# A change to a kernel

A Trainium2 kernel in Tile for eight cores. Each change is traced through the code before it is run; then its result is given, and at the end why.

## The inputs

From the reference program:

~~~python
D_MODEL = 1024
BATCH = 1
SEQ = 1024
DEPTH = 1
SSM_EXPAND = 2
SSM_D_INNER = SSM_EXPAND * D_MODEL
SSM_HEAD_DIM = 64
SSM_HEADS = SSM_D_INNER // SSM_HEAD_DIM
SSM_GROUPS = 4
SSM_HEADS_PER_GROUP = SSM_HEADS // SSM_GROUPS
SSM_D_STATE = 128
SSM_CONV = 4
SSM_CHUNK = 128
SSM_BC_DIM = SSM_GROUPS * SSM_D_STATE
SSM_CONV_DIM = SSM_D_INNER + 2 * SSM_BC_DIM
SSM_NORM_GROUP = SSM_D_INNER // SSM_GROUPS
SSM_DT_MIN = 0.001
SSM_DT_MAX = 0.1
LRU_WIDTH = 1280
LRU_BLOCKS = 10
LRU_BLOCK = LRU_WIDTH // LRU_BLOCKS
LRU_CONV = 4
LRU_C = 8.0
FFN_HIDDEN = -(-8 * D_MODEL // (3 * 256)) * 256
RMS_EPS = 1e-6
N_GATES = 2 * D_MODEL
IN_PROJ_DIM = N_GATES + SSM_D_INNER + SSM_CONV_DIM + SSM_HEADS + 2 * LRU_WIDTH
IN_SPLITS = (
    N_GATES,
    N_GATES + SSM_D_INNER,
    N_GATES + SSM_D_INNER + SSM_CONV_DIM,
    N_GATES + SSM_D_INNER + SSM_CONV_DIM + SSM_HEADS,
    N_GATES + SSM_D_INNER + SSM_CONV_DIM + SSM_HEADS + LRU_WIDTH,
)
~~~

The reference program's inputs, by name, type and shape, before any split over the cores:

~~~text
x: bfloat16 [1, 1024, 1024]
norm1_w: bfloat16 [1, 1024]
w_in: bfloat16 [1, 1024, 9760]
b_branch_gate: bfloat16 [1, 2048]
ssm_conv_w: bfloat16 [1, 4, 3072]
ssm_conv_b: bfloat16 [1, 3072]
ssm_dt_bias: bfloat16 [1, 32]
ssm_a_log: bfloat16 [1, 32]
ssm_d: bfloat16 [1, 32]
ssm_norm_w: bfloat16 [1, 2048]
w_out_ssm: bfloat16 [1, 2048, 1024]
lru_conv_w: bfloat16 [1, 4, 1280]
lru_conv_b: bfloat16 [1, 1280]
lru_w_r: bfloat16 [1, 10, 128, 128]
lru_b_r: bfloat16 [1, 1280]
lru_w_i: bfloat16 [1, 10, 128, 128]
lru_b_i: bfloat16 [1, 1280]
lru_lambda: bfloat16 [1, 1280]
w_out_lru: bfloat16 [1, 1280, 1024]
w_out: bfloat16 [1, 1024, 1024]
norm2_w: bfloat16 [1, 1024]
w_ffn_in: bfloat16 [1, 1024, 5632]
w_ffn_out: bfloat16 [1, 2816, 1024]
norm_f_w: bfloat16 [1024]
~~~

## The kernel

This version passes the check below. Lines that stand in the diff are not repeated here, as marked.

~~~python
from concourse import mybir
import concourse.bass as bass
from concourse.kernels.custom_comms.mesh import (
# ... lines 4 to 9 stand in the diff
BF = mybir.dt.bfloat16
F32 = mybir.dt.float32
EPS = 1e-6
GROUPS = [list(range(8))]
KB = 1024
def input_shard_spec():
    return {}
def kernel(tc, ins, outs):
    nc = tc.nc
    pid = nc.partition_id()
    with tc.sbuf_pool(name="cst", bufs=1) as cst_p, tc.sbuf_pool(name="mem", bufs=1) as mem, \
            tc.psum_pool(name="psb", bufs=3) as psb_p, tc.psum_pool(name="pss", bufs=2) as pss_p:
        with tc.manual_schedule(engines={ET.PE, ET.Activation, ET.DVE, ET.SP}):
            body(tc, nc, pid, ins, outs, cst_p, mem, psb_p, pss_p)
def body(tc, nc, pid, ins, outs, cst_p, mem, psb_p, pss_p):
    grp = pid // 2
    quad = pid // 4
    out = outs[0]
    V, S, G, T, SY = nc.vector, nc.scalar, nc.gpsimd, nc.tensor, nc.sync
    def big(name):
        return psb_p.tile([128, 1024], F32, name=name, tag="big")
    def sm(shape, dt, name):
        return pss_p.tile(shape, dt, name=name, tag="sm")
    def at(off_kb, shape, dt, name):
# ... lines 34 to 75 stand in the diff
    ident_f = cst([128, 128], F32, "ident_f")
    G.affine_select(out=ident_f[:], in_=ones_f[:], pattern=[[-1, 128]], compare_op=ALU.is_equal,
                    fill=0.0, base=0, channel_multiplier=1)
# ... lines 79 to 97 stand in the diff
    ni2 = cst([128, 32], BF, "ni2")
    V.tensor_scalar(ni2[:], i2[:], -1.0, None, op0=ALU.mult)
    ones = cst([128, 128], BF, "ones")
# ... lines 101 to 196 stand in the diff
    V.tensor_tensor(x1[:], pdt[:], dtb[:].unsqueeze(1).to_broadcast([128, 8, 4]), op=ALU.add)
    V.tensor_scalar(e1[:], x1[:], -1.0, None, op0=ALU.mult)
# ... lines 199 to 219 stand in the diff
    V.tensor_tensor(hl[:, 32:64], csb[:, 0, :], hl[:, 0:32], op=ALU.subtract)
    dec = cst([128, 32], F32, "dec")
    V.tensor_tensor(dec[:], csb[:, 1, :], csb[:, 0, :], op=ALU.subtract)
# ... lines 223 to 260 stand in the diff
    zs = at(162, [128, 2, 1024], BF, "zs")
    cbm = at(166, [128, 1024], BF, "cbm")
    bt = at(168, [128, 8, 128], BF, "bt")
# ... lines 264 to 295 stand in the diff
        pe = big("pe")
        for c in range(8):
            j = 4 * c + h
            sl = slice(128 * c, 128 * c + 128)
            T.matmul(pe[:, sl], i2[:, j:j + 1].to_broadcast([128, 128]), csr[:], start=True, stop=True)
        pl = big("pl")
        for c in range(8):
            j = 4 * c + h
            sl = slice(128 * c, 128 * c + 128)
            T.matmul(pl[:, sl], i2[:, j:j + 1].to_broadcast([128, 128]), csr[:], start=True, stop=False)
            T.matmul(pl[:, sl], csr[:], ni2[:, j:j + 1].to_broadcast([128, 128]), start=False, stop=False)
# ... lines 307 to 313 stand in the diff
        for c in range(4):
            for q in range(2):
                T.transpose(pxt[:, c, 128 * q:128 * q + 128], xs[:, q, 128 * (4 * g + c):128 * (4 * g + c) + 128], ident[:])
        pv = pxt[:].rearrange("p c (h e) -> p (c h) e", h=4)
        gs = slice(4 * g, 4 * g + 4)
        for dst, sc in ((xde, dtd), (xdt, dt)):
# ... lines 320 to 332 stand in the diff
            T.matmul(p_[:, 128 * c:128 * c + 128], bt[:, c, :], xde[:, c, 128 * q:128 * q + 128], start=True, stop=True)
        return p_
    def recur(q, p_):
        V.tensor_copy(st[:, 1, 128 * q:128 * q + 128], p_[:, 0:128])
        for c in range(1, 7):
            for hh in range(2):
                h = 2 * q + hh
# ... lines 340 to 354 stand in the diff
    rcvL = at(12, [128, 8, 2, 128], BF, "rcvL")
    sndG = at(16, [128, 8, 2, 128], BF, "sndG")
    rcvG = at(20, [128, 8, 2, 128], BF, "rcvG")
    def a2a(rcv, snd):
        tile_mesh_alltoall_device(tc, rcv[:].rearrange("p r a t -> p r (a t)"), snd[:].rearrange("p r a t -> p r (a t)"),
                                  replica_groups=GROUPS)
    def lru_gates(b):
        pg = []
        for m in range(2):
            p_ = big("pri")
            for hf in range(2):
                T.matmul(p_[:, 512 * hf:512 * hf + 512], wr[:, 2 * b + m, :], us[b][:, 512 * hf:512 * hf + 512], start=True, stop=True)
            pg.append(p_)
        thr = at(116, [128, 1024], F32, "thr%d" % b)
# ... lines 369 to 376 stand in the diff
    def lru_v(b, thi, tt, aa):
        v = at([128, 100][b], [128, 1024], F32, "v%d" % b)
        V.tensor_tensor(v[:], aa[:], aa[:], op=ALU.mult)
        V.scalar_tensor_tensor(v[:], v[:], 1.0, tt[:], op0=ALU.add, op1=ALU.mult)
        V.scalar_tensor_tensor(thi[:], thi[:], 1.0, us[b][:], op0=ALU.add, op1=ALU.mult)
        return v
    def ydiag(q):
        py = big("py")
        for c in range(8):
            sl = slice(128 * c, 128 * c + 128)
            for hh in range(2):
                h = 2 * q + hh
                T.matmul(py[64 * hh:64 * hh + 64, sl], xdt[:, c, 64 * h:64 * h + 64], Lh[h][:, sl],
                         start=True, stop=(c == 0))
            if c > 0:
                for hh in range(2):
                    h = 2 * q + hh
                    T.matmul(py[64 * hh:64 * hh + 64, sl], st[:, c, 64 * h:64 * h + 64], Eh[h][:, sl],
                             start=False, stop=True)
# ... lines 396 to 418 stand in the diff
        thi, tt, aa = g
        V.tensor_tensor(thi[:], thi[:], sq[:], op=ALU.mult)
# ... lines 421 to 432 stand in the diff
    wfo = ins["w_ffn_out"][0].rearrange("(k p) n -> p k n", p=128)
    slots = [154 + 4 * i for i in range(7)] + [116 + 4 * i for i in range(5)] + [76 + 4 * i for i in range(10)] + \
        [56 + 4 * i for i in range(5)] + [24 + 4 * i for i in range(8)]
    fw, fo = [], []
    n = 0
    for j in range(11):
        a = at(slots[n], [128, 8, 256], BF, "fwg%d" % j)
        SY.dma_start(out=a[:], in_=wfi[:, :, 256 * j:256 * j + 256])
        b = at(slots[n + 1], [128, 8, 256], BF, "fwu%d" % j)
        SY.dma_start(out=b[:], in_=wfi[:, :, 2816 + 256 * j:2816 + 256 * j + 256])
        c = at(slots[n + 2], [128, 2, 1024], BF, "fwo%d" % j)
        SY.dma_start(out=c[:], in_=wfo[:, 2 * j:2 * j + 2, :])
# ... lines 445 to 464 stand in the diff
    ossm = big("ossm")
    for t in range(8):
        for k in range(16):
            T.matmul(ossm[:, 128 * t:128 * t + 128], ws[:, k, 128 * t:128 * t + 128], yw[:, k, :], start=(k == 0), stop=(k == 15))
    t2 = at(194, [128, 8, 128], BF, "t2")
    V.scalar_tensor_tensor(t2[:], rcvG[:, :, 0, :], 1.0, ossm[:].rearrange("p (t k) -> p t k", t=8), op0=ALU.add, op1=ALU.mult)
    olru = big("olru")
    lr_src = [(i, 0) for i in range(8)] + [(0, 1), (4, 1)]
    for t in range(8):
        for k in range(10):
            rr, aa = lr_src[k]
            T.matmul(olru[:, 128 * t:128 * t + 128], wl[:, k, 128 * t:128 * t + 128], rcvL[:, rr, aa, :], start=(k == 0), stop=(k == 9))
    t1 = at(8, [128, 8, 128], BF, "t1")
    ph = big("ph")
    for hf in range(2):
        ts_ = slice(4 * hf, 4 * hf + 4)
        V.scalar_tensor_tensor(t1[:, ts_, :], rcvG[:, ts_, 1, :], 1.0, olru[:, 512 * hf:512 * hf + 512].rearrange("p (t k) -> p t k", t=4),
                               op0=ALU.add, op1=ALU.mult)
        V.tensor_tensor(t2[:, ts_, :], t2[:, ts_, :], t1[:, ts_, :], op=ALU.add)
    for k in range(8):
        for hf in range(2):
            T.matmul(ph[:, 512 * hf:512 * hf + 512], t2[:, k, :], wo[:, k, 512 * hf:512 * hf + 512], start=(k == 0), stop=(k == 7))
    h1 = at(0, [128, 1024], F32, "h1")
    hn = at(8, [128, 1024], BF, "hn")
    hnT = at(10, [128, 8, 128], BF, "hnT")
    h2 = at(16, [128, 1024], F32, "h2")
    ob = at(22, [128, 1024], BF, "ob")
    def rms(src, junk, name):
        s_ = cst([128, 2], F32, name + "s")
        for hf in range(2):
            S.activation(junk[:, 512 * hf:512 * hf + 512], src[:, 512 * hf:512 * hf + 512], AF.Square, accum_out=s_[:, hf:hf + 1])
        m_ = cst([128, 1], F32, name + "m")
        V.tensor_tensor(m_[:], s_[:, 0:1], s_[:, 1:2], op=ALU.add)
        V.tensor_scalar(m_[:], m_[:], 1.0 / 1024, EPS, op0=ALU.mult, op1=ALU.add)
        r_ = cst([128, 1], F32, name + "r")
        G.tensor_tensor(r_[:], m_[:], nhalf[:, 0:1], op=ALU.pow)
        return r_
    for hf in range(2):
        hs = slice(512 * hf, 512 * hf + 512)
        V.scalar_tensor_tensor(h1[:, hs], ph[:, hs], 0.5, xown[:, hs], op0=ALU.mult, op1=ALU.add)
    r2 = rms(h1, hn, "n2")
    V.tensor_scalar(hn[:], h1[:], r2[:], None, op0=ALU.mult)
    pT = sm([128, 8, 128], BF, "pT2")
    for k in range(8):
        T.transpose(pT[:, k, :], hn[:, 128 * k:128 * k + 128], ident[:])
    V.tensor_tensor(hnT[:], pT[:], scol[:, 16:24].unsqueeze(2).to_broadcast([128, 8, 128]), op=ALU.mult)
    po = big("po")
    acts = [None] * 11
    def ffn_in(j):
        pf = sm([128, 4, 128], F32, "pf")
        for m in range(4):
            wt = fw[j][m // 2]
            for k in range(8):
                T.matmul(pf[:, m, :], wt[:, k, 128 * (m % 2):128 * (m % 2) + 128], hnT[:, k, :], start=(k == 0), stop=(k == 7))
        sg = at(20 + 0.5 * (j % 2), [128, 2, 128], BF, "sg")
        S.activation(sg[:], pf[:, 0:2, :], AF.Silu)
        ac = at(21 + 0.5 * (j % 2), [128, 2, 128], BF, "ac")
        V.tensor_tensor(ac[:], sg[:], pf[:, 2:4, :], op=ALU.mult)
        acts[j] = ac
    def ffn_out(j):
        for m in range(2):
            for hf in range(2):
                T.matmul(po[:, 512 * hf:512 * hf + 512], acts[j][:, m, :], fo[j][:, m, 512 * hf:512 * hf + 512],
                         start=(j == 0 and m == 0), stop=(j == 10 and m == 1))
    ffn_in(0)
    for j in range(1, 11):
        ffn_in(j)
        ffn_out(j - 1)
    ffn_out(10)
    for hf in range(2):
        hs = slice(512 * hf, 512 * hf + 512)
        V.tensor_tensor(h2[:, hs], po[:, hs], h1[:, hs], op=ALU.add)
# ... lines 537 to 541 stand in the diff
~~~

## The check

Each version is built for the chip and then run in the instruction-level simulator with its race detector on. The run must end, and the outputs must be finite and agree with the reference within bounds. A version can fail by a data race, a semaphore race, a deadlock, NaN or inf, wrong values, a read of memory that it has not written, or a refusal by the build. The simulator fills memory that was never written with NaN and refuses most reads of bytes that still belong to an earlier tile. Tile gives a tile its slot at its first write; tiles of one tag take their slots in the order in which the code first writes them, while other ready work may be reordered; a deadlock over slots is found when the kernel is built.

## Change 1, to the kernel above

~~~diff
--- before.py
+++ after.py
@@ -4,6 +4,8 @@
     tile_mesh_allgather_device,
     tile_mesh_alltoall_device,
 )
+from concourse.libnrt import PhysicalAddress, logical_to_physical_core_id
+from concourse.replica_groups import get_dma_mask_from_physical
 AF = mybir.ActivationFunctionType
 ALU = mybir.AluOpType
 ET = mybir.EngineType
@@ -34,42 +36,25 @@
         return mem.tile(shape, dt, name=name, offset=int(off_kb * KB))
     def cst(shape, dt, name):
         return cst_p.tile(shape, dt, name=name)
+    xown = cst([128, 1024], BF, "xown")
+    SY.dma_start(out=xown[:], in_=ins["x"][0, bass.ds(pid * 128, 128), :])
     srow = cst([32, 128], BF, "srow")
     SY.dma_start(out=srow[24:32, :], in_=ins["norm1_w"][0].rearrange("(r c) -> r c", c=128))
-    x = ins["x"][0].rearrange("(t p) d -> t p d", p=128)
-    xi = []
-    for i in range(8):
-        t = at(116 + 2 * i, [128, 1024], BF, "xi%d" % i)
-        SY.dma_start(out=t[:], in_=x[i])
-        xi.append(t)
     wv = ins["w_in"][0].rearrange("(k p) n -> p k n", p=128)
     wdt = cst([128, 8, 4], BF, "wdt")
-    def load_w(kb, off, n, name):
-        w = at(kb, [128, 8, n], BF, name)
+    def load_w(w, off, n):
         SY.dma_start(out=w[:], in_=wv[:, :, bass.ds(off, n)])
-        return w
     lx_o = [pid * 128, quad * 128 + 1024]
-    wB = load_w(92, grp * 128 + 6144, 128, "wB")
+    wB = at(92, [128, 8, 128], BF, "wB")
+    wC = at(94, [128, 8, 128], BF, "wC")
+    wX = at(96, [128, 8, 256], BF, "wX")
+    wZ = at(100, [128, 8, 256], BF, "wZ")
+    wLX = [at(104 + 2 * b, [128, 8, 128], BF, "wLX%d" % b) for b in range(2)]
+    wLY = [at(108 + 2 * b, [128, 8, 128], BF, "wLY%d" % b) for b in range(2)]
+    wG = [at(112 + 2 * b, [128, 8, 128], BF, "wG%d" % b) for b in range(2)]
+    load_w(wB, grp * 128 + 6144, 128)
     SY.dma_start(out=wdt[:], in_=wv[:, :, bass.ds(pid * 4 + 7168, 4)])
-    wC = load_w(94, grp * 128 + 6656, 128, "wC")
-    wX = load_w(96, pid * 256 + 4096, 256, "wX")
-    wZ = load_w(100, pid * 256 + 2048, 256, "wZ")
-    wLX = [load_w(104 + 2 * b, lx_o[b] + 7200, 128, "wLX%d" % b) for b in range(2)]
-    wr = cst([128, 4, 128], BF, "wr")
-    for b in range(2):
-        row = pid if b == 0 else quad + 8
-        for m, nm in enumerate(("lru_w_r", "lru_w_i")):
-            SY.dma_start(out=wr[:, 2 * b + m, :], in_=ins[nm][0, bass.ds(row, 1)].rearrange("h i j -> i (h j)"))
-    wLY = [load_w(108 + 2 * b, lx_o[b] + 8480, 128, "wLY%d" % b) for b in range(2)]
-    wG = [load_w(112 + 2 * b, pid * 128 + 1024 * b, 128, "wG%d" % b) for b in range(2)]
-    ws = at(24, [128, 16, 1024], BF, "ws")
-    wl = at(56, [128, 10, 1024], BF, "wl")
-    wsv = ins["w_out_ssm"][0].rearrange("(k p) n -> p k n", p=128)
-    for i in range(2):
-        SY.dma_start(out=ws[:, 8 * i:8 * i + 8], in_=wsv[:, 8 * i:8 * i + 8])
-    xown = cst([128, 1024], BF, "xown")
-    SY.dma_start(out=xown[:], in_=ins["x"][0, bass.ds(pid * 128, 128), :])
-    SY.dma_start(out=wl[:], in_=ins["w_out_lru"][0].rearrange("(k p) n -> p k n", p=128))
+    load_w(wC, grp * 128 + 6656, 128)
     S.preload_act_table_set("natural_log_exp_and_others")
     ones_f = cst([128, 128], F32, "ones_f")
     V.memset(ones_f[:], 1.0)
@@ -79,19 +64,94 @@
     tri_f = cst([128, 128], F32, "tri_f")
     G.affine_select(out=tri_f[:], in_=ones_f[:], pattern=[[1, 128]], compare_op=ALU.is_ge,
                     fill=0.0, base=0, channel_multiplier=-1)
+    prow = cst([128, 128], BF, "prow")
+    V.memset(prow[:], 0.0)
     eps_c = cst([128, 1], F32, "eps_c")
     V.memset(eps_c[:], EPS)
     nhalf = cst([128, 4], F32, "nhalf")
     V.memset(nhalf[:], -0.5)
-    prow = cst([64, 128], BF, "prow")
-    V.memset(prow[:], 0.0)
+    ident = cst([128, 128], BF, "ident")
+    V.tensor_copy(ident[:], ident_f[:])
+    cw, cb = ins["ssm_conv_w"][0], ins["ssm_conv_b"]
+    lw = ins["lru_conv_w"][0]
+    for q in range(2):
+        S.dma_start(out=prow[4 * q:4 * q + 4, :], in_=cw[:, bass.ds(pid * 256 + 128 * q, 128)])
+    for q in range(2):
+        S.dma_start(out=prow[8 + 4 * q:12 + 4 * q, :], in_=cw[:, bass.ds(grp * 128 + 2048 + 512 * q, 128)])
+    hs = at(116, [128, 8, 128], BF, "hs")
+    jk = at(118, [128, 1024], BF, "jk")
+    ss = cst([128, 2], F32, "ss")
+    rs = cst([128, 1], F32, "rs")
+    S.activation(jk[:, 0:512], xown[:, 0:512], AF.Square, accum_out=ss[:, 0:1])
+    V.scalar_tensor_tensor(jk[:, 512:1024], xown[:, 512:1024], 1.0, xown[:, 512:1024], op0=ALU.mult, op1=ALU.mult,
+                           accum_out=ss[:, 1:2])
+    V.tensor_tensor(rs[:], ss[:, 0:1], ss[:, 1:2], op=ALU.add)
+    S.activation(rs[:], rs[:], AF.Ln, scale=1.0 / 1024, bias=eps_c[:])
+    S.activation(rs[:], rs[:], AF.Exp, scale=-0.5)
+    pt2 = sm([128, 32], BF, "pt2")
+    T.transpose(pt2[:], srow[:], ident[0:32, 0:32])
+    scol = cst([128, 32], F32, "scol")
+    V.tensor_copy(scol[:, 24:32], pt2[:, 24:32])
+    xn = at(120, [128, 1024], BF, "xn")
+    for hf in range(2):
+        V.tensor_scalar(xn[:, 512 * hf:512 * hf + 512], xown[:, 512 * hf:512 * hf + 512], rs[:], None, op0=ALU.mult)
+    hT = [at(76 + 8 * i, [128, 8, 4, 128], BF, "hT%d" % i) for i in range(2)]
+    for i in range(2):
+        pT = sm([128, 4, 128], BF, "pT")
+        for kk in range(4):
+            k = 4 * i + kk
+            T.transpose(pT[:, kk, :], xn[:, 128 * k:128 * k + 128], ident[:])
+        V.tensor_tensor(hs[:, 4 * i:4 * i + 4, :], pT[:], scol[:, 24 + 4 * i:28 + 4 * i].unsqueeze(2).to_broadcast([128, 4, 128]),
+                        op=ALU.mult)
+        tile_mesh_allgather_device(tc, hT[i][:].rearrange("p r k t -> p r (k t)"), hs[:, 4 * i:4 * i + 4, :].rearrange("p k t -> p (k t)"),
+                                   "R p f -> S p R f", replica_groups=GROUPS)
+    dtb = cst([128, 4], BF, "dtb")
+    alog = cst([128, 4], BF, "alog")
+    G.dma_start(out=dtb[:], in_=ins["ssm_dt_bias"][0, bass.ds(pid * 4, 4)].partition_broadcast(128))
+    G.dma_start(out=alog[:], in_=ins["ssm_a_log"][0, bass.ds(pid * 4, 4)].partition_broadcast(128))
+    for q in range(2):
+        S.dma_start(out=prow[16 + q:17 + q, :], in_=cb[:, bass.ds(pid * 256 + 128 * q, 128)])
+        S.dma_start(out=prow[18 + q:19 + q, :], in_=cb[:, bass.ds(grp * 128 + 2048 + 512 * q, 128)])
+    for i, nm in enumerate(("lru_conv_b", "lru_b_r", "lru_b_i", "lru_lambda")):
+        G.dma_start(out=prow[32 + 10 * i:42 + 10 * i, :], in_=ins[nm][0].rearrange("(r c) -> r c", c=128))
+    for k in range(4):
+        G.dma_start(out=prow[72 + 10 * k:82 + 10 * k, :], in_=lw[k].rearrange("(r c) -> r c", c=128))
+    for i in range(2):
+        G.dma_start(out=prow[20 + i:21 + i, :], in_=ins["b_branch_gate"][:, bass.ds(pid * 128 + 1024 * i, 128)])
+    dsk = cst([128, 2], BF, "dsk")
+    for q in range(2):
+        for hh in range(2):
+            G.dma_start(out=dsk[64 * hh:64 * hh + 64, q:q + 1],
+                        in_=ins["ssm_d"][0, bass.ds(pid * 4 + 2 * q + hh, 1)].partition_broadcast(64))
+    G.dma_start(out=srow[0:16, :], in_=ins["ssm_norm_w"][0].rearrange("(r c) -> r c", c=128))
+    G.dma_start(out=srow[16:24, :], in_=ins["norm2_w"][0].rearrange("(r c) -> r c", c=128))
+    nf_b = cst([128, 1024], BF, "nf_b")
+    G.dma_start(out=nf_b[:], in_=ins["norm_f_w"][:].partition_broadcast(128))
+    V.tensor_copy(wX[:, 0, 0:1], hT[0][:, 0, 0, 0:1])
+    load_w(wX, pid * 256 + 4096, 256)
+    load_w(wZ, pid * 256 + 2048, 256)
+    for b in range(2):
+        load_w(wLX[b], lx_o[b] + 7200, 128)
+    wr = cst([128, 4, 128], BF, "wr")
+    for b in range(2):
+        row = pid if b == 0 else quad + 8
+        for m, nm in enumerate(("lru_w_r", "lru_w_i")):
+            SY.dma_start(out=wr[:, 2 * b + m, :], in_=ins[nm][0, bass.ds(row, 1)].rearrange("h i j -> i (h j)"))
+    for b in range(2):
+        load_w(wLY[b], lx_o[b] + 8480, 128)
+    for b in range(2):
+        load_w(wG[b], pid * 128 + 1024 * b, 128)
+    ws = at(24, [128, 16, 1024], BF, "ws")
+    wl = at(56, [128, 10, 1024], BF, "wl")
+    wsv = ins["w_out_ssm"][0].rearrange("(k p) n -> p k n", p=128)
+    for i in range(2):
+        SY.dma_start(out=ws[:, 8 * i:8 * i + 8], in_=wsv[:, 8 * i:8 * i + 8])
+    SY.dma_start(out=wl[:], in_=ins["w_out_lru"][0].rearrange("(k p) n -> p k n", p=128))
     hl = cst([128, 128], BF, "hl")
     V.memset(hl[:], 0.0)
     ub = [at(182 + 2.0625 * i, [128, 1028], BF, "ub%d" % i) for i in range(2)]
     for u in ub:
         V.memset(u[:, 0:4], 0.0)
-    ident = cst([128, 128], BF, "ident")
-    V.tensor_copy(ident[:], ident_f[:])
     i2 = cst([128, 32], BF, "i2")
     V.memset(i2[:], 0.0)
     V.tensor_tensor(i2[0:64, :], ident_f[0:64, 0:32], ident_f[0:64, 32:64], op=ALU.add)
@@ -101,96 +161,31 @@
     V.tensor_copy(ones[:], ones_f[:])
     negmask = cst([128, 128], BF, "negmask")
     V.tensor_scalar(negmask[:], tri_f[:], 1.0, 1e30, op0=ALU.subtract, op1=ALU.mult)
-    pcol = cst([128, 64], F32, "pcol")
-    scol = cst([128, 32], F32, "scol")
-    G.dma_start(out=srow[0:16, :], in_=ins["ssm_norm_w"][0].rearrange("(r c) -> r c", c=128))
-    G.dma_start(out=srow[16:24, :], in_=ins["norm2_w"][0].rearrange("(r c) -> r c", c=128))
-    dtb = cst([128, 4], BF, "dtb")
-    alog = cst([128, 4], BF, "alog")
-    G.dma_start(out=dtb[:], in_=ins["ssm_dt_bias"][0, bass.ds(pid * 4, 4)].partition_broadcast(128))
-    G.dma_start(out=alog[:], in_=ins["ssm_a_log"][0, bass.ds(pid * 4, 4)].partition_broadcast(128))
-    cw, cb = ins["ssm_conv_w"], ins["ssm_conv_b"]
-    lw = ins["lru_conv_w"]
-    xs_o = [pid * 256, pid * 256 + 128, grp * 128 + 2048, grp * 128 + 2560]
-    for i in (2, 3, 0, 1):
-        G.dma_start(out=prow[4 * i:4 * i + 4, :], in_=cw[0, :, bass.ds(xs_o[i], 128)])
-        G.dma_start(out=prow[24 + i:25 + i, :], in_=cb[:, bass.ds(xs_o[i], 128)])
-    for i in range(2):
-        G.dma_start(out=prow[16 + 4 * i:20 + 4 * i, :], in_=lw[0, :, bass.ds(lx_o[i], 128)])
-    r = 28
-    for nm in ("lru_conv_b", "lru_b_r", "lru_b_i", "lru_lambda"):
-        for i in range(2):
-            G.dma_start(out=prow[r:r + 1, :], in_=ins[nm][:, bass.ds(lx_o[i], 128)])
-            r += 1
-    for i in range(2):
-        G.dma_start(out=prow[r:r + 1, :], in_=ins["b_branch_gate"][:, bass.ds(pid * 128 + 1024 * i, 128)])
-        r += 1
-    dsk = cst([128, 2], BF, "dsk")
-    for q in range(2):
-        for hh in range(2):
-            G.dma_start(out=dsk[64 * hh:64 * hh + 64, q:q + 1],
-                        in_=ins["ssm_d"][0, bass.ds(pid * 4 + 2 * q + hh, 1)].partition_broadcast(64))
-    nf_b = cst([128, 1024], BF, "nf_b")
-    G.dma_start(out=nf_b[:], in_=ins["norm_f_w"][:].partition_broadcast(128))
-    pt2 = sm([128, 32], BF, "pt2")
-    T.transpose(pt2[:], srow[:], ident[0:32, 0:32])
-    V.tensor_copy(scol[:], pt2[:])
-    hT = at(76, [128, 8, 1024], BF, "hT")
-    ss = cst([128, 8], F32, "ss")
-    rs = cst([128, 8], F32, "rs")
-    jk = [at(132 + 2 * i, [128, 1024], BF, "jk%d" % i) for i in range(2)]
-    def xstats(i):
-        if i % 2 == 0:
-            S.activation(jk[0][:], xi[i][:], AF.Square, accum_out=ss[:, i:i + 1])
-        else:
-            V.scalar_tensor_tensor(jk[1][:], xi[i][:], 1.0, xi[i][:], op0=ALU.mult, op1=ALU.mult, accum_out=ss[:, i:i + 1])
-    def xscale(g):
-        gs = slice(4 * g, 4 * g + 4)
-        S.activation(rs[:, gs], ss[:, gs], AF.Ln, scale=1.0 / 1024, bias=eps_c[:])
-        S.activation(rs[:, gs], rs[:, gs], AF.Exp, scale=-0.5)
-        for i in range(4 * g, 4 * g + 4):
-            V.tensor_scalar(xi[i][:], xi[i][:], rs[:, i:i + 1], None, op0=ALU.mult)
-    def xtrans(g):
-        for k2 in range(4):
-            pT = sm([128, 2, 512], BF, "pT")
-            for kk in range(2):
-                k = 2 * k2 + kk
-                for i in range(4):
-                    T.transpose(pT[:, kk, 128 * i:128 * i + 128], xi[4 * g + i][:, 128 * k:128 * k + 128], ident[:])
-            k = 2 * k2
-            V.tensor_scalar(hT[:, k, 512 * g:512 * g + 512], pT[:, 0, :], scol[:, 24 + k:25 + k], None, op0=ALU.mult)
-            S.mul(hT[:, k + 1, 512 * g:512 * g + 512], pT[:, 1, :], scol[:, 25 + k:26 + k])
     def proj_half(ps, w, j, hf):
+        o = ps[:, 512 * hf:512 * hf + 512].rearrange("p (r t) -> p r t", r=4)
         for k in range(8):
-            T.matmul(ps[:, 512 * hf:512 * hf + 512], w[:, k, 128 * j:128 * j + 128],
-                     hT[:, k, 512 * hf:512 * hf + 512], start=(k == 0), stop=(k == 7))
+            T.matmul(o, w[:, k, 128 * j:128 * j + 128], hT[k // 4][:, 4 * hf:4 * hf + 4, k % 4, :], start=(k == 0), stop=(k == 7))
     def proj(w, j, name):
         ps = big(name)
-        proj_half(ps, w, j, 0)
-        proj_half(ps, w, j, 1)
+        for i in range(2):
+            for hf in range(2):
+                o = ps[:, 512 * hf:512 * hf + 512].rearrange("p (r t) -> p r t", r=4)
+                for k in range(4 * i, 4 * i + 4):
+                    T.matmul(o, w[:, k, 128 * j:128 * j + 128], hT[i][:, 4 * hf:4 * hf + 4, k % 4, :], start=(k == 0), stop=(k == 7))
         return ps
-    for i in range(4):
-        xstats(i)
-    xscale(0)
-    xstats(4)
-    xstats(5)
-    xtrans(0)
-    xstats(6)
-    xstats(7)
-    xscale(1)
-    pB = big("pB")
-    proj_half(pB, wB, 0, 0)
-    xtrans(1)
-    pt = sm([128, 64], BF, "pt")
-    T.transpose(pt[:], prow[:], ident[0:64, 0:64])
-    V.tensor_copy(pcol[:], pt[:])
-    aexp = cst([128, 4], F32, "aexp")
-    S.activation(aexp[:], alog[:], AF.Exp)
+    pB = proj(wB, 0, "pB")
     pdt = sm([128, 8, 4], F32, "pdt")
     for c in range(8):
         for k in range(8):
-            T.matmul(pdt[:, c, :], hT[:, k, 128 * c:128 * c + 128], wdt[:, k, :], start=(k == 0), stop=(k == 7))
-    proj_half(pB, wB, 0, 1)
+            T.matmul(pdt[:, c, :], hT[k // 4][:, c, k % 4, :], wdt[:, k, :], start=(k == 0), stop=(k == 7))
+    aexp = cst([128, 4], F32, "aexp")
+    S.activation(aexp[:], alog[:], AF.Exp)
+    pC = big("pC")
+    proj_half(pC, wC, 0, 0)
+    pt = sm([128, 128], BF, "pt")
+    T.transpose(pt[:], prow[:], ident[:])
+    pcol = cst([128, 128], F32, "pcol")
+    lcol = cst([128, 2, 8], F32, "lcol")
     dt = cst([128, 8, 4], F32, "dt")
     x1 = cst([128, 8, 4], F32, "x1")
     e1 = cst([128, 8, 4], F32, "e1")
@@ -199,21 +194,24 @@
     V.tensor_tensor(e1[:], e1[:], x1[:], op=ALU.min)
     S.activation(e1[:], e1[:], AF.Exp)
     S.activation(e1[:], e1[:], AF.Ln, bias=1.0)
+    V.tensor_copy(pcol[:], pt[:])
+    pl_ = pcol[:, 32:112].rearrange("p (i b) -> p i b", b=10)
+    for b in range(2):
+        V.tensor_copy(lcol[:, b, :].unsqueeze(2), pl_[:, :, bass.ds(pid if b == 0 else quad + 8, 1)])
     nl = cst([128, 2], F32, "nl")
-    V.tensor_scalar(nl[:], pcol[:, 34:36], -1.0, None, op0=ALU.mult)
+    V.tensor_scalar(nl[:], lcol[:, :, 3], -1.0, None, op0=ALU.mult)
     nab = cst([128, 2], F32, "nab")
-    V.tensor_tensor(nab[:], nl[:], pcol[:, 34:36], op=ALU.min)
+    V.tensor_tensor(nab[:], nl[:], lcol[:, :, 3], op=ALU.min)
+    V.scalar_tensor_tensor(dt[:], x1[:], 0.0, e1[:], op0=ALU.max, op1=ALU.add)
     S.activation(nab[:], nab[:], AF.Exp)
     S.activation(nab[:], nab[:], AF.Ln, bias=1.0)
-    V.scalar_tensor_tensor(dt[:], x1[:], 0.0, e1[:], op0=ALU.max, op1=ALU.add)
     dA = cst([128, 8, 4], F32, "dA")
     V.scalar_tensor_tensor(dA[:], dt[:], -1.0, aexp[:].unsqueeze(1).to_broadcast([128, 8, 4]), op0=ALU.mult, op1=ALU.mult)
     pcs = sm([128, 2, 32], F32, "pcs")
     dA2 = dA[:].rearrange("p c h -> p (c h)")
+    proj_half(pC, wC, 0, 1)
     T.matmul(pcs[:, 0, :], tri_f[:], dA2, start=True, stop=True)
     T.matmul(pcs[:, 1, :], ones_f[:], dA2, start=True, stop=True)
-    pC = big("pC")
-    proj_half(pC, wC, 0, 0)
     csb = cst([128, 2, 32], F32, "csb")
     V.tensor_copy(csb[:], pcs[:])
     V.tensor_copy(hl[:, 0:32], csb[:, 0, :])
@@ -223,38 +221,47 @@
     S.activation(dec[:], dec[:], AF.Exp)
     cd = cst([128, 8, 4], F32, "cd")
     S.activation(cd[:].rearrange("p c h -> p (c h)"), csb[:, 1, :], AF.Exp)
-    pr = sm([128, 128], BF, "pr")
-    T.transpose(pr[:], hl[:], ident[:])
-    proj_half(pC, wC, 0, 1)
+    S.preload_act_table_set("silu_and_others")
+    def late_params():
+        V.tensor_copy(scol[:, 0:24], pt3[:, 0:24])
+        V.scalar_tensor_tensor(ch[:], nl[:], 0.0, nab[:], op0=ALU.max, op1=ALU.add)
+        V.tensor_scalar(ch[:], ch[:], 4.0, None, op0=ALU.mult)
+        V.tensor_scalar(nch[:], ch[:], -1.0, None, op0=ALU.mult)
+        V.tensor_scalar(hb[:], lcol[:, :, 1:3], 0.5, None, op0=ALU.mult)
+        V.tensor_scalar(hg[:], pcol[:, 20:22], 0.5, None, op0=ALU.mult)
+        V.tensor_copy(dsk_f[:], dsk[:])
+    dtd = cst([128, 8, 4], F32, "dtd")
+    ch = cst([128, 2], F32, "ch")
+    nch = cst([128, 2], F32, "nch")
+    hb = cst([128, 2, 2], F32, "hb")
+    hg = cst([128, 2], F32, "hg")
+    dsk_f = cst([128, 2], F32, "dsk_f")
     csr = cst([128, 128], BF, "csr")
-    V.tensor_copy(csr[:], pr[:])
-    dtd = cst([128, 8, 4], F32, "dtd")
-    V.tensor_tensor(dtd[:], dt[:], dec[:].rearrange("p (c h) -> p c h", h=4), op=ALU.mult)
-    ch = cst([128, 2], F32, "ch")
-    V.scalar_tensor_tensor(ch[:], nl[:], 0.0, nab[:], op0=ALU.max, op1=ALU.add)
-    V.tensor_scalar(ch[:], ch[:], 4.0, None, op0=ALU.mult)
-    nch = cst([128, 2], F32, "nch")
-    V.tensor_scalar(nch[:], ch[:], -1.0, None, op0=ALU.mult)
-    hb = cst([128, 4], F32, "hb")
-    V.tensor_scalar(hb[:], pcol[:, 30:34], 0.5, None, op0=ALU.mult)
-    hg = cst([128, 2], F32, "hg")
-    V.tensor_scalar(hg[:], pcol[:, 36:38], 0.5, None, op0=ALU.mult)
-    dsk_f = cst([128, 2], F32, "dsk_f")
-    V.tensor_copy(dsk_f[:], dsk[:])
     cnt = [0]
-    def evict(ps):
-        u = ub[cnt[0] % 2]
+    accs = [at(186.25 + 2 * i, [128, 1024], BF, "acc%d" % i) for i in range(2)]
+    pp = [at(122 + 2 * i, [128, 1024], BF, "pp%d" % i) for i in range(3)]
+    def evict(ps, w3, bc):
+        n_ = cnt[0] % 2
         cnt[0] += 1
-        S.copy(u[:, 4:1028], ps[:])
-        return u
-    accs = [at(186.25 + 2 * i, [128, 1024], BF, "acc%d" % i) for i in range(2)]
-    def conv(u, wc, bc, dst):
-        acc = accs[cnt[0] % 2]
-        V.tensor_scalar(acc[:], u[:, 4:1028], pcol[:, wc + 3:wc + 4], pcol[:, bc:bc + 1], op0=ALU.mult, op1=ALU.add)
-        for t in (2, 1, 0):
-            o = dst if (t == 0 and dst is not None) else acc[:]
-            V.scalar_tensor_tensor(o, u[:, t + 1:t + 1025], pcol[:, wc + t:wc + t + 1], acc[:], op0=ALU.mult, op1=ALU.add)
+        S.copy(ub[n_][:, 4:1028], ps[:])
+        S.activation(accs[n_][:], ps[:], AF.Identity, scale=w3, bias=bc)
+        return ub[n_], accs[n_]
+    def conv(ua, wcol, dst):
+        u, acc = ua
+        for t in range(3):
+            V.tensor_scalar(pp[t][:], u[:, t + 1:t + 1025], wcol(t), None, op0=ALU.mult)
+        V.tensor_tensor(pp[0][:], pp[0][:], pp[1][:], op=ALU.add)
+        V.tensor_tensor(acc[:], acc[:], pp[2][:], op=ALU.add)
+        V.tensor_tensor(acc[:] if dst is None else dst, pp[0][:], acc[:], op=ALU.add)
         return acc
+    def scol_(i):
+        return lambda t: pcol[:, 4 * i + t:4 * i + t + 1]
+    def lcol_(b):
+        return lambda t: lcol[:, b, 4 + t:5 + t]
+    def evict_s(ps, i):
+        return evict(ps, pcol[:, 4 * i + 3:4 * i + 4], pcol[:, 16 + (i if i < 2 else i):17 + i])
+    def evict_l(ps, b):
+        return evict(ps, lcol[:, b, 7:8], lcol[:, b, 0:1])
     Bs = at(154, [128, 1024], BF, "Bs")
     Cs = at(156, [128, 1024], BF, "Cs")
     xs = at(158, [128, 2, 1024], BF, "xs")
@@ -264,32 +271,40 @@
     xdt = at(170, [128, 8, 256], BF, "xdt")
     xde = at(174, [128, 8, 256], BF, "xde")
     st = at(178, [128, 8, 256], BF, "st")
-    u = evict(pB)
-    a = conv(u, 8, 26, None)
-    u = evict(pC)
+    uB = evict_s(pB, 2)
+    uC = evict_s(pC, 3)
+    a = conv(uB, scol_(2), None)
+    S.activation(Bs[:], a[:], AF.Silu)
     pX0 = proj(wX, 0, "pX0")
-    S.activation(Bs[:], a[:], AF.Silu)
-    a = conv(u, 12, 27, None)
-    u = evict(pX0)
+    pr = sm([128, 128], BF, "pr")
+    T.transpose(pr[:], hl[:], ident[:])
+    pt3 = sm([128, 32], BF, "pt3")
+    T.transpose(pt3[:], srow[:], ident[0:32, 0:32])
+    V.tensor_copy(csr[:], pr[:])
+    V.tensor_tensor(dtd[:], dt[:], dec[:].rearrange("p (c h) -> p c h", h=4), op=ALU.mult)
+    a = conv(uC, scol_(3), None)
+    uX0 = evict_s(pX0, 0)
+    S.activation(Cs[:], a[:], AF.Silu)
     pX1 = proj(wX, 1, "pX1")
-    S.activation(Cs[:], a[:], AF.Silu)
-    a = conv(u, 0, 24, None)
-    u = evict(pX1)
+    late_params()
+    a = conv(uX0, scol_(0), None)
+    uX1 = evict_s(pX1, 1)
+    S.activation(xs[:, 0, :], a[:], AF.Silu)
     pZ0 = proj(wZ, 0, "pZ0")
+    a = conv(uX1, scol_(1), None)
     S.activation(zs[:, 0, :], pZ0[:], AF.Silu)
-    S.activation(xs[:, 0, :], a[:], AF.Silu)
-    a = conv(u, 4, 25, None)
+    S.activation(xs[:, 1, :], a[:], AF.Silu)
     pcb = big("pcb")
     pbt = sm([128, 8, 128], BF, "pbt")
     for c in range(8):
         sl = slice(128 * c, 128 * c + 128)
         T.matmul(pcb[:, sl], Bs[:, sl], Cs[:, sl], start=True, stop=True)
         T.transpose(pbt[:, c, :], Bs[:, sl], ident[:])
-    S.copy(bt[:], pbt[:])
+    V.tensor_copy(bt[:], pbt[:])
     pZ1 = proj(wZ, 1, "pZ1")
-    S.activation(xs[:, 1, :], a[:], AF.Silu)
+    S.copy(cbm[:], pcb[:])
     S.activation(zs[:, 1, :], pZ1[:], AF.Silu)
-    S.copy(cbm[:], pcb[:])
+    S.preload_act_table_set("exp_and_others")
     Eh = [at(138 + 2 * h, [128, 1024], BF, "E%d" % h) for h in range(4)]
     Lh = [at(146 + 2 * h, [128, 1024], BF, "L%d" % h) for h in range(4)]
     def decay_mm(h):
@@ -307,7 +322,7 @@
             T.matmul(pl[:, sl], ident[:], negmask[:], start=False, stop=True)
         S.activation(Eh[h][:], pe[:], AF.Exp)
         S.activation(Lh[h][:], pl[:], AF.Exp)
-        V.tensor_tensor(Eh[h][:], Eh[h][:], Cs[:], op=ALU.mult)
+        G.tensor_tensor(Eh[h][:], Eh[h][:], Cs[:], op=ALU.mult)
         V.tensor_tensor(Lh[h][:], Lh[h][:], cbm[:], op=ALU.mult)
     def xt(g):
         pxt = sm([128, 4, 256], BF, "pxt")
@@ -320,13 +335,6 @@
             V.tensor_tensor(dst[:, gs, :].rearrange("p c (h e) -> p (c h) e", h=4), pv,
                             sc[:, gs, :].rearrange("p c h -> p (c h)").unsqueeze(2).to_broadcast([128, 16, 64]), op=ALU.mult)
     us = [at(190.25 + 2 * b, [128, 1024], BF, "lu%d" % b) for b in range(2)]
-    xt(0)
-    decay_mm(0)
-    xt(1)
-    decay_mm(1)
-    pL0 = proj(wLX[0], 0, "pL0")
-    u0 = evict(pL0)
-    pst = []
     def states(q):
         p_ = big("pst")
         for c in range(7):
@@ -340,15 +348,21 @@
                 o = 64 * h
                 V.scalar_tensor_tensor(st[:, c + 1, o:o + 64], st[:, c, o:o + 64], cd[:, c, h:h + 1],
                                        p_[:, 128 * c + 64 * hh:128 * c + 64 * hh + 64], op0=ALU.mult, op1=ALU.add)
+    decay_mm(0)
+    xt(0)
+    xt(1)
+    decay_mm(1)
+    ps0 = states(0)
+    recur(0, ps0)
+    pL0 = proj(wLX[0], 0, "pL0")
+    uL0 = evict_l(pL0, 0)
     decay_mm(2)
-    ps0 = states(0)
-    conv(u0, 16, 28, us[0][:])
-    decay_mm(3)
-    recur(0, ps0)
-    pL1 = proj(wLX[1], 0, "pL1")
-    u1 = evict(pL1)
     ps1 = states(1)
     recur(1, ps1)
+    conv(uL0, lcol_(0), us[0][:])
+    decay_mm(3)
+    pL1 = proj(wLX[1], 0, "pL1")
+    uL1 = evict_l(pL1, 1)
     sndS = at(0, [128, 8, 2, 128], BF, "sndS")
     rcvS = at(4, [128, 8, 2, 128], BF, "rcvS")
     sndL = at(8, [128, 8, 2, 128], BF, "sndL")
@@ -369,8 +383,8 @@
         thi = at([120, 92][b], [128, 1024], BF, "thi%d" % b)
         tt = at([122, 94][b], [128, 1024], BF, "tt%d" % b)
         aa = at([124, 96][b], [128, 1024], F32, "at%d" % b)
-        S.activation(thr[:], pg[0][:], AF.Tanh, scale=0.5, bias=hb[:, b:b + 1])
-        S.activation(thi[:], pg[1][:], AF.Tanh, scale=0.5, bias=hb[:, 2 + b:3 + b])
+        S.activation(thr[:], pg[0][:], AF.Tanh, scale=0.5, bias=hb[:, b, 0:1])
+        S.activation(thi[:], pg[1][:], AF.Tanh, scale=0.5, bias=hb[:, b, 1:2])
         S.activation(tt[:], thr[:], AF.Tanh, scale=ch[:, b:b + 1], bias=ch[:, b:b + 1])
         S.activation(aa[:], thr[:], AF.Exp, scale=nch[:, b:b + 1], bias=nch[:, b:b + 1])
         return thi, tt, aa
@@ -396,23 +410,22 @@
         V.scalar_tensor_tensor(xs[:, q, :], xs[:, q, :], dsk_f[:, q:q + 1], py[:], op0=ALU.mult, op1=ALU.add)
         V.tensor_tensor(sndS[:, :, q, :], xs[:, q, :].rearrange("p (s t) -> p s t", s=8),
                         zs[:, q, :].rearrange("p (s t) -> p s t", s=8), op=ALU.mult)
-    g0 = lru_gates(0)
     ydiag(0)
-    pLY0 = proj(wLY[0], 0, "pLY0")
     ydiag(1)
     a2a(rcvS, sndS)
-    conv(u1, 20, 29, us[1][:])
+    g0 = lru_gates(0)
+    conv(uL1, lcol_(1), us[1][:])
     v0 = lru_v(0, *g0)
+    pLY0 = proj(wLY[0], 0, "pLY0")
     g1 = lru_gates(1)
+    v1 = lru_v(1, *g1)
     sq0 = at(132, [128, 1024], BF, "sq0")
     S.activation(sq0[:], v0[:], AF.Sqrt, scale=0.25)
-    pG0 = proj(wG[0], 0, "pG0")
-    v1 = lru_v(1, *g1)
     sq1 = at(104, [128, 1024], BF, "sq1")
     S.activation(sq1[:], v1[:], AF.Sqrt, scale=0.25)
+    pLY1 = proj(wLY[1], 0, "pLY1")
     ge0 = at(134, [128, 1024], BF, "ge0")
     S.activation(ge0[:], pLY0[:], AF.Gelu_apprx_tanh)
-    pLY1 = proj(wLY[1], 0, "pLY1")
     ge1 = at(136, [128, 1024], BF, "ge1")
     S.activation(ge1[:], pLY1[:], AF.Gelu_apprx_tanh)
     for b, (g, sq, ge) in enumerate(((g0, sq0, ge0), (g1, sq1, ge1))):
@@ -421,12 +434,27 @@
         V.tensor_tensor_scan(tt[:], aa[:], thi[:], 0.0, op0=ALU.mult, op1=ALU.add)
         V.tensor_tensor(sndL[:, :, b, :], tt[:].rearrange("p (s t) -> p s t", s=8),
                         ge[:].rearrange("p (s t) -> p s t", s=8), op=ALU.mult)
+        if b == 0:
+            sqr = at(182, [128, 4, 4, 128], BF, "sqr")
+            rv = rcvS[:].rearrange("p (g r) a t -> p g (r a) t", g=4)
+            V.tensor_tensor(sqr[:], rv, rv, op=ALU.mult)
     a2a(rcvL, sndL)
+    pG0 = proj(wG[0], 0, "pG0")
     S.activation(sndG[:, :, 0, :], pG0[:].rearrange("p (s t) -> p s t", s=8), AF.Tanh, scale=0.5, bias=hg[:, 0:1])
+    yw = at(186, [128, 16, 128], BF, "yw")
+    G.tensor_tensor(yw[:], rcvS[:].rearrange("p r a t -> p (r a) t"),
+                    scol[:, 0:16].unsqueeze(2).to_broadcast([128, 16, 128]), op=ALU.mult)
+    pssq = sm([128, 4, 128], F32, "pssq")
+    for kk in range(4):
+        T.matmul(pssq[:], ones[:], sqr[:, :, kk, :], start=(kk == 0), stop=(kk == 3))
+    rg = at(190, [128, 4, 128], F32, "rg")
+    V.tensor_scalar(rg[:], pssq[:], 1.0 / 512, EPS, op0=ALU.mult, op1=ALU.add)
+    rgb = at(192, [128, 4, 128], BF, "rgb")
+    G.tensor_tensor(rgb[:], rg[:], nhalf[:].unsqueeze(2).to_broadcast([128, 4, 128]), op=ALU.pow)
     pG1 = proj(wG[1], 0, "pG1")
     S.activation(sndG[:, :, 1, :], pG1[:].rearrange("p (s t) -> p s t", s=8), AF.Tanh, scale=0.5, bias=hg[:, 1:2])
     a2a(rcvG, sndG)
-    S.preload_act_table_set("natural_log_exp_and_others")
+    S.preload_act_table_set("silu_and_others")
     wo = at(138, [128, 8, 1024], BF, "wo")
     SY.dma_start(out=wo[:], in_=ins["w_out"][0].rearrange("(k p) n -> p k n", p=128))
     wfi = ins["w_ffn_in"][0].rearrange("(k p) n -> p k n", p=128)
@@ -445,20 +473,6 @@
         fw.append((a, b))
         fo.append(c)
         n += 3
-    sqr = at(182, [128, 4, 4, 128], BF, "sqr")
-    rv = rcvS[:].rearrange("p (g r) a t -> p g (r a) t", g=4)
-    V.tensor_tensor(sqr[:], rv, rv, op=ALU.mult)
-    pssq = sm([128, 4, 128], F32, "pssq")
-    for kk in range(4):
-        T.matmul(pssq[:], ones[:], sqr[:, :, kk, :], start=(kk == 0), stop=(kk == 3))
-    rg = at(190, [128, 4, 128], F32, "rg")
-    S.activation(rg[:], pssq[:], AF.Ln, scale=1.0 / 512, bias=eps_c[:])
-    rgb = at(192, [128, 4, 128], BF, "rgb")
-    S.activation(rgb[:], rg[:], AF.Exp, scale=-0.5)
-    S.preload_act_table_set("silu_and_others")
-    yw = at(186, [128, 16, 128], BF, "yw")
-    V.tensor_tensor(yw[:], rcvS[:].rearrange("p r a t -> p (r a) t"),
-                    scol[:, 0:16].unsqueeze(2).to_broadcast([128, 16, 128]), op=ALU.mult)
     for g in range(4):
         V.tensor_tensor(yw[:, 4 * g:4 * g + 4, :], yw[:, 4 * g:4 * g + 4, :],
                         rgb[:, g:g + 1, :].to_broadcast([128, 4, 128]), op=ALU.mult)
@@ -537,5 +551,19 @@
     r3 = rms(h2, hn, "n3")
     V.scalar_tensor_tensor(ob[:], h2[:], r3[:], nf_b[:], op0=ALU.mult, op1=ALU.mult)
     oall = at(138, [128, 8, 1024], BF, "oall")
-    tile_mesh_allgather_device(tc, oall[:], ob[:], "R p f -> S p R f", replica_groups=GROUPS)
-    SY.dma_start(out=out[0].rearrange("(r p) d -> p r d", p=128), in_=oall[:])
+    with tc.collective(replica_groups=GROUPS, shared_outs=[oall[:]], sems=1) as cc:
+        (recv,) = cc.sems
+        for arm in tc.SwitchCoreId([ET.Pool], n=128):
+            me = arm.logical % 8
+            node = arm.node_id_4
+            phys = [logical_to_physical_core_id(arm.logical - me + r, node) for r in range(8)]
+            root = PhysicalAddress.from_phys(phys[0], node_id=node)
+            if me == 0:
+                total = sum(bin(get_dma_mask_from_physical(phys[r], phys[0])).count("1") for r in range(1, 8))
+                cc.wait_entry_barrier(synchronizes=[])
+                cc.wait_inc(recv, total, acquire=[oall[:]])
+            else:
+                cc.remote_dma(oall[:, me, :], ob[:], remote_sem=recv, pid=root.pnc, routing_id=root.rid,
+                              dma_engine_mask=get_dma_mask_from_physical(phys[me], phys[0]))
+    SY.dma_start(out=out[0, 0:128, :], in_=ob[:])
+    SY.dma_start(out=out[0, 128:1024, :].rearrange("(r p) d -> p r d", p=128), in_=oall[:, 1:8, :])
~~~

### Trace

1. The diff, hunk by hunk.
   - Imports: `PhysicalAddress`, the core-id map and the DMA mask helper.
   - Loads: `xi` goes, `xown` moves to the front. `wX` to `wl` load later, behind a one-column `V.tensor_copy` from `hT[0]`.
   - Parameters: `prow` grows to 128 rows. Of `srow`, only `srow[24:32]` is loaded early.
   - Norm: each core normalises its own 128 rows. Two allgathers fill `hT[0]` (76 KiB) and `hT[1]` (84).
   - Projections: operands become `hT[k // 4][:, r, k % 4, :]`. `pcol` becomes 128 wide and `lcol` is new.
   - Conv: `evict` also writes `accs`, and `pp` is new at 122 to 128.
   - Order: `xt`, `states`, `recur`, the gates and the gate projections move. The `Eh` multiply goes to GpSimd.
   - Group norm: `sqr`, `yw`, `pssq` and `rgb` move earlier, with two GpSimd operations.
   - Output: a remote DMA into core 0's `oall` replaces the allgather.

2. The parameter indices. `prow` rows 32 to 71 hold four ten-row vectors, and rows 72 to 111 hold four conv taps of ten rows. `pcol[:, 32:112]` viewed as 8 by 10 gives `lcol` entries 0 bias, 1 b_r, 2 b_i, 3 lambda, 4 to 7 taps. `nl` reads 3, `hb` reads 1:3, `evict_l` reads 7 and 0. The SSM tap for i=3 is row 15 and its bias row 19, as loaded. Gate rows 20 and 21 match `hg`. `V.memset(prow[:], 0.0)` writes rows 22 to 31 and 112 to 127 before the whole-tile transpose. These agree.

3. The `hT` indices. For k=0, 3, 4, 7 the tile is 0, 0, 1, 1 and the inner index 0, 3, 0, 3. The gather places `(k t)` per rank, so `hT[1][:, c, 3, :]` is block 7 of tokens 128c onward. Half hf=1 takes ranks 4 to 7, giving 512 columns, one bank. The matmul shapes agree.

4. Is every row written that the first `srow` transpose reads? The only earlier write is `SY.dma_start(out=srow[24:32, :], ...)`. Then comes `T.transpose(pt2[:], srow[:], ident[0:32, 0:32])`, whose input is all 32 partitions. The loads `srow[0:16, :]` and `srow[16:24, :]` stand after it and after both gathers in the code. Unlike `prow` and `hl`, `srow` has no memset in the hunk that holds its allocation. So 24 rows by 128 bf16 were never written at this read.

5. Can the later loads come first? They are traced later, so they are writes after a read and wait for the transpose. Does the narrow copy `scol[:, 24:32]` hide it? It limits what is used of `pt2`, not what PE reads. The Trainium skill, on TensorE transpose, describes it as a matmul with identity as the other operand; if computed literally, a NaN row times zero would reach columns 24 to 31 too. If the data is merely moved, columns 24 to 31 are clean, but the unwritten bytes are still read. `pt3` repeats the transpose after the loads, which repairs 0:24 but leaves the first read as it is. This suspicion stays open as a fault.

6. Conv buffers. `pp` occupies 122 to 128 while `tt0` is at 122 and `aa0` at 124 to 128. `lru_gates(0)` is coded before `conv(uL1, ...)`, which uses `pp` again. Is it a slot cycle? `tt0` on ScalarE needs the last `pp` access on VectorE. That conv needs `uL1` and `acc`, evicted by ScalarE before the gates, and precedes `lru_v(0)` on VectorE. The waits run one way, so it closes.

7. PSUM slots. Tag `sm` has two; its first tiles are pt2, pT, pT, pdt, pt, pcs, pr, pt3, pbt, pxt. `pr` needs `pt` released by the `pcol` copy, `pt3` needs `pcs` released by `csb`, `pbt` needs the `csr` copy, and `pxt` needs `late_params`. Every releasing copy precedes its waiter's dependants on VectorE. In `big`, `pLY0` holds one slot while the two `pri` of gates 1 take the others; they are freed by tanh before `pLY1`. No cycle appears.

8. Rotation of `ub` and `accs`: B, C, X0, X1, L0, L1 alternate 0 and 1. X0 overwrites `accs[0]` after `Bs` has read it on the same ScalarE queue, with Tile's dependency. This is ordered.

9. GpSimd operands: `Eh`, `Cs`, `rcvS`, `scol`, `rg` and `nhalf` are all SBUF. `pssq` is read by VectorE. Legal under the skill's rule that GpSimd has no PSUM access.

10. Space. The highest `mem` tile still ends at 196 KiB (200704 bytes). The `cst` tiles sum to about 11168 bytes with 32-byte rounding, so 211872 against about 212,800 usable. It fits, by roughly 0.9 KiB.

11. The gather at the end. Core 0 waits for the summed mask bits of senders 1 to 7; slot 0 is unused and rows 0:128 come from `ob`. Its count and columns are consistent. On cores 1 to 7 nothing writes the local `oall`, yet every core runs `in_=oall[:, 1:8, :]`. Those bytes at 138 to 154 last held `wo`. `shared_outs` declares them as collective output, and how the simulator then treats them is not printed, nor whether all cores' outputs are compared. A second suspicion, weaker.

12. Weighing: the `srow` read occurs on every core and every schedule, early, before any collective finishes. It should be met before the `oall` read. A read of never-written memory is the forecast; NaN is the nearest alternative if the simulator lets the read through. If transposes of unwritten rows are tolerated, the riskiest access left is `oall` on the other cores.

Verdict before the run: it reads memory that it has not written, or goes out of bounds (chance of passing: 30 in 100).

### Result

The version read memory that it had not written, or went out of bounds.

~~~text
concourse.bass_interp.WorkerFailure: Worker process crashed during simulation: 2 (exit code 1), 5 (exit code 1), 8 (exit code 1)
Worker 2 raised RuntimeError: Attempt to read data for sbuf tensor oall_1850 (id: 184) accessed memory that's potentially conflicting with
- wo_1055 (line 36, id: 115)
(The other workers' errors are in this exception's `raised`, and on stderr.)
~~~

## Trying a fix

Step 11 found this: off core 0 nothing writes the local `oall`, so the read of `oall[:, 1:8, :]` meets `wo` at 138 KiB. A local write must come first; it also keeps that output finite. Step 4's `srow` has the same slip and is cleared too.

~~~diff
--- before.py
+++ after.py
@@ -40,4 +40,5 @@
     SY.dma_start(out=xown[:], in_=ins["x"][0, bass.ds(pid * 128, 128), :])
     srow = cst([32, 128], BF, "srow")
+    V.memset(srow[:], 0.0)
     SY.dma_start(out=srow[24:32, :], in_=ins["norm1_w"][0].rearrange("(r c) -> r c", c=128))
     wv = ins["w_in"][0].rearrange("(k p) n -> p k n", p=128)
@@ -525,4 +526,6 @@
     po = big("po")
     acts = [None] * 11
+    oall = at(138, [128, 8, 1024], BF, "oall")
+    G.memset(oall[:], 0.0)
     def ffn_in(j):
         pf = sm([128, 4, 128], F32, "pf")
@@ -551,5 +554,4 @@
     r3 = rms(h2, hn, "n3")
     V.scalar_tensor_tensor(ob[:], h2[:], r3[:], nf_b[:], op0=ALU.mult, op1=ALU.mult)
-    oall = at(138, [128, 8, 1024], BF, "oall")
     with tc.collective(replica_groups=GROUPS, shared_outs=[oall[:]], sems=1) as cc:
         (recv,) = cc.sems
~~~

The memset follows the last read of `wo`, so every core owns written bytes at 138 to 154 KiB before its output DMA. No space is added. On core 0 the peers' writes must come after the memset, which rests on the entry barrier covering `shared_outs`. The other risk is that outputs of cores 1 to 7 are compared, since they now hold zeros in rows 128 onward. A pass is somewhat more likely than not. Chance of passing: 70 in 100.

The patched version passed the check.

The run confirms that a local write of `oall` ends the refusal; the patched version was not run on a chip. The `srow` memset is not shown to be needed. The `oall` memset mainly quiets the check: cores 1 to 7 store zeros in rows 128 to 1023 instead of `wo` bytes. It adds a write of 16 KiB per partition on every core. The read could instead be taken away by limiting the output DMA of `oall` to core 0; that was not tried, and it would leave those rows unwritten on cores 1 to 7.

## Why change 1 failed

The deciding rule is the checker's stated one: most reads of bytes that still belong to an earlier tile are refused. The replaced allgather wrote `oall` on every core, which protected the same output read.

By the code, a chip running the failing version would store stale `wo` bytes in rows 128 to 1023 of the outputs of cores 1 to 7. Those stores do not touch core 0's `oall`.

The trace in hindsight. The forecast was right. It was reached mainly by a wrong cause: step 12 put `srow` first, with "It should be met before the `oall` read". The run reported the pair that step 11 had called "A second suspicion, weaker". Step 12's "A read of never-written memory is the forecast" does not fit it either: the refused bytes had been written, as `wo`.

The reads in steps 4 and 5 are real: `srow[0:24]` is unwritten at the `pt2` transpose. The workers that failed at `oall` had that transpose in their code too, and the printed error is not about it. The effect of that read on a chip is not run.

The result settles the first doubt of step 11: `shared_outs` does not count as a write on the sending cores. The second, whether all cores' outputs are compared, is only inferred: zeros pass, so rows 128 to 1023 of cores 1 to 7 are likely not compared. The recounted 11168 and 211872 in step 10 hold, with roughly 0.9 KiB spare.

To carry over. When an allgather becomes a gather to one core, check on every sending core who writes the gathered tile before any read left after the join, and which earlier tile holds its bytes.
